# A change to a kernel

A Trainium2 kernel in raw Bass. Each change is traced through the code before it is run; then its result is given, and at the end why.

## The inputs

From the reference program:

~~~python
D_MODEL = 1024
BATCH = 1
SEQ = 128
DEPTH = 2
DEC_BATCH = 1
DEC_SEQ = 256
PAST_LEN = 128
GRID_W = 64
N_EVEN = (DEPTH + 1) // 2
N_ODD = DEPTH // 2
H_RET = 4
RET_DK = 128
RET_DV = 128
RET_W = H_RET * RET_DV
RET_CHUNK = 128
H_DIFF = 4
DIFF_QK = 64
DIFF_V = 128
DIFF_W = H_DIFF * DIFF_V
Q_BLOCK = 128
ROPE_BASE = 10000.0
HY_BANDS = 16
HY_EMB = 1 + 2 * HY_BANDS
HY_FH = 64
HY_DECAY_TARGET = 1e-2
HY_FAST = 0.3
HY_SLOW = 1.5
HY_SHIFT = 0.05
N_EXPERTS = 16
N_GROUPS = 4
TOP_K = 2
D_FF_EXPERT = 512
ALPHA = (2 * DEPTH) ** 0.25
BETA = (8 * DEPTH) ** -0.25
LN_EPS = 1e-5
kernel_name = 'hybrid_retention_diffattn_hyena_moe_diffusion_step'
~~~

The reference program's inputs, by name, type and shape:

~~~text
x_prompt: float32 [1, 128, 1024]
x_sample: float32 [1, 256, 1024]
cache_diff_k: float32 [1, 1, 128, 4, 128]
cache_diff_v: float32 [1, 1, 128, 4, 128]
state_ret_fwd: float32 [1, 1, 4, 128, 128]
state_ret_bwd: float32 [1, 1, 4, 128, 128]
c: float32 [1, 1024]
c_ctx: float32 [1024]
ada_w: float32 [2, 1024, 6144]
ada_b: float32 [2, 6144]
ln_w: float32 [2, 2, 1024]
ln_b: float32 [2, 2, 1024]
ev_w_in: float32 [1, 1024, 3584]
ev_w_out: float32 [1, 1024, 1024]
ret_decay_fwd: float32 [1, 4]
ret_decay_bwd: float32 [1, 4]
ret_gn_w: float32 [1, 512]
diff_lambda: float32 [1, 4, 64]
diff_subln_w: float32 [1, 128]
hy_w_in: float32 [1, 1024, 3072]
hy_conv_w: float32 [1, 3, 3072]
hy_conv_b: float32 [1, 3072]
hy_ffn_w1: float32 [1, 33, 64]
hy_ffn_b1: float32 [1, 64]
hy_ffn_w2: float32 [1, 64, 64]
hy_ffn_b2: float32 [1, 64]
hy_ffn_w3: float32 [1, 64, 2048]
hy_freq: float32 [1, 64]
hy_filter_bias: float32 [1, 1024]
hy_w_out: float32 [1, 1024, 1024]
router_w: float32 [1024, 16]
router_bias: float32 [16]
moe_w_gate: float32 [2, 16, 1024, 512]
moe_w_up: float32 [2, 16, 1024, 512]
moe_w_down: float32 [2, 16, 512, 1024]
~~~

## The kernel

This version passes the check below. Parts that the changes do not touch are left out, as marked.

~~~python
import math
from contextlib import ExitStack
import concourse.bass as bass
from concourse import mybir
import numpy as np
F32 = mybir.dt.float32
I32 = mybir.dt.int32
ACT = mybir.ActivationFunctionType
ALU = mybir.AluOpType
AX = mybir.AxisListType.X
P = 128
D = 1024
KT = D // P
NT = 3
T = NT * P
# ... lines 16 to 18 left out
NE = 16
NG = 4
FT = 4
BLK = 32
HALF = 256
MAX_BLOCKS = NE + 2 * T // BLK
# ... lines 25 to 32 left out
ROUND = 1.5 * 2.0 ** 23
# ... lines 34 to 36 left out
MOE_RING = 11
EXPERT_ORDER = [0, 1, 3, 4, 5, 6, 2, 7, 8, 9, 10, 11, 12, 13, 14, 15]
FIRST_PAIRS = {0: (3, 4), 1: (0, 1), 2: (6, 7), 3: (9, 10)}
FIRST_DOWNS = {0: 8, 1: 2, 2: 5}
def slots_of_places():
    pairs, downs, pair_from, down_from = dict(FIRST_PAIRS), dict(FIRST_DOWNS), {}, {}
    for n, place in enumerate(range(len(FIRST_PAIRS), len(EXPERT_ORDER))):
        pair_from[place] = EXPERT_ORDER[n]
        pairs[place] = pairs[pair_from[place]]
# ... lines 46 to 52 left out
STAGING = RING - 1
# ... lines 54 to 60 left out
BEFORE = (pair_chunks(0, 0) + pair_chunks(0, 1) + matrix_chunks("ev_in", 0, 3) + pair_chunks(0, 3) + matrix_chunks("ev_in", 3, 7)
# ... lines 62 to 68 left out
def ring_slots():
    experts = [slot for place in range(NE)
               for slot in (*PLACE_PAIR[place], PLACE_DOWN[place])]
    slots = [(i + 2) % STAGING for i in range(len(BEFORE))] + experts
    slots += [0, 1, 3, 4, 2, 0, 1, 3, 4, 2, 0, 1, 3, 4, 2, 0, 3, 4] + experts
    seen = [0] * MOE_RING
    held, full, before = [None] * MOE_RING, [], []
# ... lines 76 to 81 left out
SLOT, FULL, PREVIOUS = ring_slots()
K_ID, K_TRI, K_ONE, K_KEYG, K_KEYE, K_WF, K_LEFT, K_J, K_RANK, K_BEFORE, K_FOLD, K_IN, K_SLOT = 0, 128, 256, 384, 388, 404, 407, 408, 409, 422, 678, 694, 695
# ... lines 84 to 92 left out
def constants():
# ... lines 94 to 108 left out
    keep[:, K_IN] = i % BLK
    keep[:, K_SLOT:K_SLOT + 2 * BLK] = np.arange(2 * BLK)
# ... lines 111 to 140 left out
    for L in (CTX, T - CTX):
# ... lines 142 to 145 left out
        deltas = np.abs(np.linspace(math.log(1e-2) / 1.5, math.log(1e-2) / 0.3, D, dtype=np.float32)).astype(np.float64)
# ... lines 147 to 151 left out
def trunk_program(nc, a, out):
    ctx = ExitStack()
    with ctx:
        def sb(name, shape, dt=F32):
            return ctx.enter_context(nc.sbuf_tensor(name, shape, dt))
        def sem(name):
            return ctx.enter_context(nc.semaphore(name))
        ring = sb("ring", [P, RING, CHUNK])
        x = sb("x", [P, NT, D])
        whole = sb("arena", [P, HT_ROOM + 20480])
        hT = whole[:, 0:KT * T].rearrange("p (k t) -> p k t", t=T)
        arena = whole[:, HT_ROOM:HT_ROOM + 20480]
        keep = sb("keep", [P, K_N])
# ... lines 165 to 171 stand in the diff
        bank = [psum[:, i * 512:(i + 1) * 512] for i in range(8)]
        joined = psum[:, 2 * 512:8 * 512].rearrange("p (q t c) -> p t q c", q=4, t=NT)
        slots = nc.dram_tensor("slot_rows", [(MAX_BLOCKS + 4) * BLK, D], F32).ap()
        gates = nc.dram_tensor("gate_rows", [2, 2, 2, D], F32).ap()
        def at(off, *dims, rows=P, src=arena):
            n = math.prod(dims)
            v = src[0:rows, off:off + n]
            if len(dims) == 2:
                return v.rearrange("p (a b) -> p a b", b=dims[1])
            if len(dims) == 3:
                return v.rearrange("p (a b c) -> p a b c", b=dims[1], c=dims[2])
            return v
        top = [0]
        def tiny(*dims, rows=P):
            off = top[0]
            top[0] += math.prod(dims)
            return at(off, *dims, rows=rows, src=small)
        ident = keep[:, K_ID:K_ID + P]
# ... lines 190 to 195 left out
        condT = tiny(KT * 2 + 32)
        modT = tiny(48, 2)
        gn_w = tiny(512)
        slot_row = gn_w[:, 0:2 * BLK]
        last_sum, less_mean = gn_w[:, 304:306], gn_w[:, 306:308]
        ln_cols = gn_w[:, 2 * BLK:2 * BLK + 2 * KT]
# ... lines 202 to 217 left out
        ffn_cols = tiny(3, rows=FH)
        mod_rows = [ring[:, STAGING, q * HALF:(q + 1) * HALF] for q in range(6)]
        cond_rows = at(18432, P, rows=16)
        hy_rows = at(18560, P, rows=104)
# ... lines 222 to 234 left out
        zeros = at(18432, D, rows=BLK)
# ... lines 236 to 240 left out
        kz23 = at(2048, 2, 512, src=xf)
        ck_raw = at(2560, 512, src=xf)
        probs = at(7680, 2, 2, 384)
        adiff = at(14848, 2, 384)
# ... lines 245 to 251 stand in the diff
        act_T = at(4096, FT, BLK)
        slot_out = at(4224, HALF)
        sel_w, sel_w1 = at(4736, T), at(5120, T)
        token_slot, token_w = at(5632, 2, T), at(6400, 2, T)
        SPARE = 7168
        norm_scratch = at(8192, D)
# ... lines 258 to 264 left out
        w3 = [at(12288, 2, 512, rows=FH), at(1536, 2, 512, rows=FH, src=hf)]
        vT = at(15360, 2, T)
        dft = at(17408, DFT_N)
        feat = at(18688, T, rows=EMB)
        arg = at(16384, T, rows=FH)
        turns = at(16768, T, rows=FH)
        sinT = at(19072, T, rows=FH)
        w1 = at(9216, FH, rows=EMB)
        w2 = at(9344, FH, rows=FH)
        LN_ROWS = 14336
        TILE_ROWS = [((512, 1024), (1536, 4096), (2560, 4608), (5120, 6144)),
                     ((3072, 3584), (4096, 4608), (5120, 5632), (6144, 6656))]
        ROWS_DUE = [128, 160, 320]
        AFFINE_DUE = 192
        affine_w, affine_b = at(13312, D), at(14336, D)
# ... lines 280 to 285 stand in the diff
            return v.rearrange("p (q c) -> p q c", q=2)
        logit_parts = at(2048, T)
        def x_place(t, k):
# ... lines 289 to 301 left out
        in_slot, pick = at(19712, 2, NT, 2 * BLK), at(19456, NT, 2 * BLK)
        begins = at(5384, NE + 1)
# ... lines 304 to 315 left out
        eps_col = tiny(1)
        idle = tiny(1)
# ... lines 318 to 321 left out
        ring_full = [sem(f"ring_full{s}") for s in range(MOE_RING)]
# ... lines 323 to 327 left out
        ada_mm, mod_row, modT_mm, modT_rdy = sem("ada_mm"), sem("mod_row"), sem("modT_mm"), sem("modT_ready")
# ... lines 329 to 342 left out
        joined_mm, last_rows = sem("joined_mm"), sem("last_rows")
        weights_rdy, spread_mm, spread_act, passed = [sem(n) for n in ("weights_ready", "spread_mm", "spread_act", "passed")]
        x_again = sem("x_again")
# ... lines 346 to 356 stand in the diff
        hy_mm, hy_act, hy_dve = sem("hy_mm"), sem("hy_act"), sem("hy_dve")
        taps_in = [sem("taps_in0"), sem("taps_in1")]
        dft_in = sem("dft_in")
# ... lines 360 to 371 left out
            return BEFORE[n] if n < MOE0 else BETWEEN[n - HYBRID1]
        def chunk_at(*what):
            return BEFORE.index(what) if what in BEFORE else HYBRID1 + BETWEEN.index(what)
# ... lines 375 to 382 stand in the diff
                return proj_mm, NT * (c + 1)
            if name == "hy_in":
                return hy_mm, 4 * (c + 1)
            return mix_mm[0 if name == "ev_out" else 1], 2 * NT - 1 + c
        def full(n):
            return ring_full[SLOT[n]], FULL[n]
        def slot_of(n):
            s = SLOT[n]
# ... lines 391 to 396 stand in the diff
            return slot_of(n).rearrange("p (k n) -> p k n", k=FT)
        def pair_of(n):
# ... lines 399 to 404 stand in the diff
            src = src[bass.ds(e * rows, rows), :].rearrange("(p k) n -> p k n", p=P)
            dst = slot8(s + j) if j < 2 else slot4(s + j)
            sp.dma_start(dst, src).then_inc(ring_full[SLOT[s + j]], 16)
        block = ctx.enter_context(nc.Block())
# ... lines 409 to 415 left out
        def norm_gate_rows(pool):
            pool.wait_ge(gate_out[1], 64)
            for group in range(2):
                pool.dma_start(at(LN_ROWS + (2 + group) * D, D), gates[0, 1, group:group + 1, :].to_broadcast([P, D])).then_inc(lnrow_in, 16)
        def tile_row(n, kind, half):
            return at(TILE_ROWS[n // 2][kind][half], 512)
        def tile_rows(pool, n):
            l = n // 2
            pool.wait_ge(gate_out[n], 64)
            for kind, src in enumerate((gates[l, 0, 0:1, :], gates[l, 0, 1:2, :], a["ln_w"][l, 0:1, :], a["ln_b"][l, 0:1, :])):
                for half in range(2):
                    pool.dma_start(tile_row(n, kind, half), src[:, half * 512:half * 512 + 512].to_broadcast([P, 512])).then_inc(lnrow_in, 16)
        def pool_gates(pool, n):
            l, q = GATE_PAIRS[n]
            pool.wait_ge(mod_row, ADA_ORDER.index((l, q)) + 1)
            for j in range(4):
                pool.dma_start(gates[l, n % 2, :, j * HALF:j * HALF + HALF],
                               mod_rows[q][j * 32:j * 32 + 2, :]).then_inc(gate_out[n], 16)
        def pool_moe(pool, l):
            S = MS[l]
            pool.wait_ge(idx_rdy, l + 1)
            pool.wait_ge(htok_act, 6 * (l + 1))
            if l == 0:
                pool.wait_ge(zeroed, 16 * ZERO_DMAS)
            for r in range(2):
                for t in range(NT):
# ... lines 442 to 471 stand in the diff
                pool.dma_start(w3[half][:, k, :], a["hy_ffn_w3"][0][:, k * D + half * 512:k * D + half * 512 + 512]).then_inc(taps_in[half], 16)
            pool.dma_start(win[half], a["c_win"][:, half * 512:half * 512 + 512].rearrange("(t p) n -> p t n", p=P)).then_inc(taps_in[half], 16)
        ROPED = (QR, KR, QD, KD)
# ... lines 475 to 478 left out
        def act_ada(act, l, q, b):
            act.wait_ge(ada_mm, ADA_ORDER.index((l, q)) + 1)
            act.activation(mod_rows[q], b[:, 0:HALF], ACT.Copy).then_inc(mod_row, 1)
        def modulation_due(m):
            return 1 + max(COLUMN_PAIRS.index((m // 2, 3 * (m % 2) + i)) for i in range(2)) + (1 if m >= 2 else 0)
        def pe_condition(pe):
            pe.wait_ge(cond_act, 1)
            pe.transpose(bank[7][:, 0:16], cond_rows, ident[0:16, 0:16]).then_inc(condT_mm, 1)
            pe.wait_ge(condT_rdy, 1)
        def pe_ada(pe, l, q, b):
            chunks = [chunk_at("ada", l, 2 * q + odd) for odd in range(2)]
            for n in chunks:
                pe.wait_ge(*full(n))
            for k in range(KT):
                for j in range(4):
                    pe.matmul(b[32 * j:32 * j + 32, 0:HALF], condT[:, 2 * k:2 * k + 32], slot8(chunks[j // 2])[:, k, j % 2 * HALF:j % 2 * HALF + HALF],
                              start=k == 0, stop=False)
            for j in range(4):
                i = 12 * l + 2 * q + j // 2
# ... lines 498 to 503 stand in the diff
                last = pe.transpose(b[:, j * P:(j + 1) * P], mod_rows[q][:, j * P:(j + 1) * P], ident)
            last.then_inc(modT_mm, 1)
        def dve_ada_columns(dve, l, q, b):
# ... lines 507 to 513 left out
        def first_place(k, t):
            if t == 0:
                return bank[2 + k % 2][:, k // 2 * P:(k // 2 + 1) * P]
            at_column = k // 2 % 2 * 2 * P + (t - 1) * P
            return bank[4 + k % 2 * 2 + k // 4][:, at_column:at_column + P]
        def first_samples(k):
            return bank[4 + k % 2 * 2 + k // 4][:, k // 2 % 2 * 2 * P:(k // 2 % 2 + 1) * 2 * P]
        def pe_first_channels(pe):
            pe.wait_ge(x_in, 32)
            for k in range(KT):
                for t in range(NT):
                    last = pe.transpose(first_place(k, t), x[:, t, k * P:(k + 1) * P], ident)
                last.then_inc(xT_mm, 1)
        def pe_norm_channels(pe, t):
            pe.wait_ge(x_rdy, t + 1)
            for half in range(2):
                for k in range(4 * half, 4 * half + 4):
                    last = pe.transpose(norm_place(t, k), x[:, t, k * P:(k + 1) * P], ident)
                last.then_inc(xT_mm, 1)
        def pe_projections(pe):
            pe.wait_ge(hT_act, 1)
            pe.wait_ge(hT_dve, 1)
            for c in range(EV_CHUNKS):
                n = chunk_at("ev_in", 0, c)
                pe.wait_ge(*full(n))
# ... lines 539 to 541 left out
                for t in range(NT):
# ... lines 543 to 545 left out
                    for k in range(KT):
                        last = pe.matmul(bank[3 * (c % 2) + t], hT[:, k, t * P:(t + 1) * P], slot8(n)[:, k, :],
                                         start=k == 0, stop=k == KT - 1)
                    last.then_inc(proj_mm, 1)
                if c == 0:
                    pe.wait_ge(hy_in_s, 16 * 5)
                    pe.transpose(bank[7][:, 0:104], hy_rows, ident[0:104, 0:104]).then_inc(hyc_mm, 1)
                if c == 2:
                    pe_ada(pe, 0, 3, bank[6])
# ... lines 555 to 557 left out
        def pe_mixer(pe):
            pe.wait_ge(proj_act, act_proj_count(6))
            pe.wait_ge(proj_dve, dve_proj_count(6))
            for u in range(16):
# ... lines 562 to 564 left out
                for t in range(NT):
                    last = pe.transpose(bank[u % 8][:, t * P:(t + 1) * P], proj[:, t, c, (u % 4) * P:(u % 4 + 1) * P], ident)
# ... lines 567 to 569 left out
            for h in range(H):
                last = pe.transpose(bank[0][:, h * P:(h + 1) * P], ck_raw[:, h * P:(h + 1) * P], ident)
# ... lines 572 to 659 left out
        def pe_output(pe, l, n0, src):
            def output(t, half):
                pe.wait_ge(*full(n0 + half))
                for k in range(KT):
                    last = pe.matmul(bank[2 * t + half], src[:, k, t * P:(t + 1) * P], slot8(n0 + half)[:, k, :],
                                     start=k == 0, stop=k == KT - 1)
                last.then_inc(mix_mm[l], 1)
            def to_channels(t):
                for half in range(2):
                    pe.wait_ge(x_half, 2 * NT * l + 2 * t + half + 1)
                    for j in range(4):
                        k = 4 * half + j
                        last = pe.transpose(x_place(t, k), x[:, t, k * P:(k + 1) * P], ident)
# ... lines 673 to 695 left out
        def pe_moe(pe, l, first):
            S = MS[l]
# ... lines 698 to 702 left out
            for u in range(6):
                t, half = divmod(u, 2)
                for j in range(4):
                    last = pe.transpose(bank[u][:, j * P:(j + 1) * P], hT[:, 4 * half + j, t * P:(t + 1) * P], ident)
                last.then_inc(htok_mm, 1)
            pe.wait_ge(mask_rdy, l + 1)
            pe.wait_ge(htok_act, 6 * (l + 1))
# ... lines 710 to 714 left out
            last.then_inc(pos_mm, 1)
            def along_tokens(b, column):
                for t in range(NT):
                    last = pe.matmul(b[:, t * P:(t + 1) * P], column(t).to_broadcast([P, P]), ident, start=True, stop=True)
                return last
            def begin_sums(b):
                pe.matmul(b, tri[:, 0:1].to_broadcast([P, P]), keep[:, 0:512], start=True, stop=False)
            pe.wait_ge(weights_rdy, l + 1)
            for r in range(2):
                last = along_tokens(bank[1 + r], lambda t: wsel[:, r, t:t + 1])
            last.then_inc(spread_mm, 1)
            for b in bank[3:]:
                begin_sums(b)
            pe.wait_ge(idx_rdy, l + 1)
            pe.wait_ge(spread_act, 2 * l + 1)
            for r, b in ((0, bank[2]), (1, bank[0])):
                last = along_tokens(b, lambda t: slot_f[:, r * NT + t:r * NT + t + 1])
            last.then_inc(spread_mm, 1)
            pe.wait_ge(table_rdy, l + 1)
# ... lines 734 to 744 stand in the diff
            def gate_and_up(s, k):
                both = pair_of(s)
                for q in range(4):
                    last = pe.matmul(bank[0][q * BLK:(q + 1) * BLK, 0:HALF], slot_inT[:, k, :],
                                     both[:, :, k, q * P:(q + 1) * P], start=k == 0, stop=k == KT - 1)
                return last
            def down(s, f):
                for q in range(4):
                    last = pe.matmul(bank[1][q * BLK:(q + 1) * BLK, 0:HALF], act_T[:, f, :],
                                     slot4(s + 2)[:, f, q * HALF:(q + 1) * HALF], start=f == 0, stop=f == FT - 1)
                return last
            def add_to_tokens(turn, closing=False):
                for t in range(NT):
# ... lines 758 to 760 left out
                    for q in range(4):
                        rows = slice(q * BLK, (q + 1) * BLK)
                        half = NT * q + t
                        last = pe.matmul(joined[:, t, q, :], sel_w[rows, t * P:(t + 1) * P], slot_out[rows, :], start=False,
# ... lines 765 to 768 left out
            def block_of_expert(b, s):
                pe.wait_ge(S["rowT"], b + 1)
                for k in range(KT):
                    if k == KT - 1:
                        pe.wait_ge(S["evac_dve"], b + 1)
                        pe.wait_ge(S["evac_act"], b + 1)
                        pe.wait_ge(S["sel"], b + 1)
                    last = gate_and_up(s, k)
                last.then_inc(S["gu_mm"], 1)
                add_to_tokens(b + 1)
                pe.wait_ge(S["act"], b * 2 + 1)
                pe.wait_ge(*full(s + 2))
# ... lines 781 to 784 left out
                down(s, 3).then_inc(S["down_mm"], 1)
            for i, place in enumerate(EXPERT_ORDER):
                n = first + 3 * place
                if i:
                    after = pe.value_load(table[0:1, begin_of[i + 2]:begin_of[i + 2] + 1], min_val=i + 2, max_val=MAX_BLOCKS) if i + 1 < NE else None
                for j in range(2):
                    pe.wait_ge(*full(n + j))
                with pe.Fori(begin, end) as b:
                    block_of_expert(b, n)
                begin, end = end, after
            blocks = pe.value_load(table[0:1, NE:NE + 1], min_val=NE, max_val=MAX_BLOCKS)
            pe.wait_ge(S["evac_dve"], blocks + 1)
            pe.wait_ge(S["evac_act"], blocks + 1)
            pe.wait_ge(S["sel"], blocks + 1)
            pe.wait_ge(S["rowT"], blocks + 1)
            pe.sem_inc(passed, 1)
            add_to_tokens(blocks + 1, closing=True).then_inc(joined_mm, 1)
        def pe_hyena(pe):
            pe.wait_ge(hT_act, 4 + 2)
            pe.wait_ge(hT_dve, 4 + 3)
            for c in range(HY_T):
                n = chunk_at("hy_in", 0, c // 4)
                pe.wait_ge(*full(n))
# ... lines 808 to 815 left out
                for k in range(KT):
                    last = pe.matmul(bank[c % 3][:, 0:T], slot8(n)[:, k, (c % 4) * P:(c % 4 + 1) * P], hT[:, k, :],
# ... lines 818 to 913 left out
            def link(ins):
                count[0] += 1
                ins.then_inc(s, 1)
                eng.wait_ge(s, count[0])
# ... lines 918 to 946 left out
        def act_norm(act, link):
# ... lines 948 to 953 left out
            act.activation(sd[:, 0:1], last_sum[:, 0:1], ACT.Sqrt, bias=eps_col, scale=1.0 / D).then_inc(ln_sd, 1)
            def normal(t):
                if t:
                    act.wait_ge(ln_var, t + 1)
                    act.activation(sd[:, t:t + 1], mv[:, t, 1:2], ACT.Sqrt, bias=eps_col, scale=1.0).then_inc(ln_sd, 1)
# ... lines 959 to 973 left out
        def act_last(act, link):
            for t in range(NT):
                act.wait_ge(ln_var, NT + t + 1)
                if t < 2:
# ... lines 978 to 980 left out
                    act.activation(sd[:, t:t + 1], last_sum[:, t:t + 1], ACT.Sqrt, bias=eps_col, scale=1.0 / D).then_inc(ln_sd, 1)
                else:
                    act.activation(sd[:, t:t + 1], mv[:, t, 1:2], ACT.Sqrt, bias=eps_col, scale=1.0).then_inc(ln_sd, 1)
        def act_tiles(act, n):
            l, m = n // 2, n + 1
            scale, shift = mod_cols(m)
            def root(t):
                act.wait_ge(tile_var, NT * l + t + 1)
                act.activation(sd[:, t:t + 1], mv[:, t, 1:2], ACT.Sqrt, bias=eps_col, scale=1.0).then_inc(tile_sd, 1)
# ... lines 990 to 1009 left out
            act.activation(logit_parts, bank[6][:, 0:T], ACT.Copy).then_inc(parts_act, 1)
# ... lines 1011 to 1064 left out
        def dve_last(dve, link):
            g, w, b = at(LN_ROWS, 2, D), at(LN_ROWS + 2 * D, D), at(LN_ROWS + 3 * D, D)
# ... lines 1067 to 1081 left out
            def norm(t):
                dve.wait_ge(ln_sd, NT + t + 1)
                link(dve.reciprocal(rstd[:, t:t + 1], sd[:, t:t + 1]))
                for part in ([slice(0, D)] if t < 2 else [slice(0, 512), slice(512, D)]):
# ... lines 1086 to 1088 left out
                    else:
                        link(dve.scalar_tensor_tensor(xp, xp, mv[:, t, 0:1], w[:, part], ALU.subtract, ALU.mult))
# ... lines 1091 to 1097 left out
        def dve_tiles(dve, link, n):
# ... lines 1099 to 1103 left out
            for t in range(NT):
# ... lines 1105 to 1115 left out
                for half, xh in enumerate(halves):
                    link(dve.scalar_tensor_tensor(xh, xh, mv[:, t, 0:1], tile_row(n, 2, half), ALU.subtract, ALU.mult))
# ... lines 1118 to 1124 left out
            last.then_inc(tile_dve, 1)
        def act_moe(act, l):
            S = MS[l]
            act.wait_ge(rlog_mm, l + 1)
# ... lines 1129 to 1136 stand in the diff
            last.then_inc(spread_act, 1)
            act.wait_ge(spread_mm, 2 * l + 2)
            for r, b in ((0, bank[2]), (1, bank[0])):
                last = act.activation(token_slot[:, r, :], b[:, 0:T], ACT.Copy)
            last.then_inc(spread_act, 1)
            act.wait_ge(table_rdy, l + 1)
            act.sem_inc(S["evac_act"], 1)
            blocks = act.value_load(table[0:1, NE:NE + 1], min_val=NE, max_val=MAX_BLOCKS)
            with act.Fori(0, blocks) as b:
                act.wait_ge(S["gu_mm"], b + 1)
# ... lines 1147 to 1152 stand in the diff
            dve.wait_ge(router_in, 32)
            link(dve.tensor_tensor(sel, score, router_b.rearrange("p (o e) -> p o e", o=1).to_broadcast([P, NT, NE]), ALU.add))
            s4 = sel.rearrange("p t (g q) -> p (t g) q", q=4)
            dve.tensor_tensor(hi2, s4[:, :, 0:4:2], s4[:, :, 1:4:2], ALU.max)
# ... lines 1157 to 1162 left out
            def first_max(o, src, key, n):
                link(dve.tensor_reduce(rmx, src, AX, ALU.max))
                mb = rmx.rearrange("p (t o) -> p t o", o=1).to_broadcast([P, NT, n])
                link(dve.tensor_tensor(o, src, mb, ALU.is_equal))
                link(dve.tensor_tensor(o, o, key.rearrange("p (o e) -> p o e", o=1).to_broadcast([P, NT, n]), ALU.mult))
# ... lines 1168 to 1173 left out
            link(dve.tensor_tensor(selm.rearrange("p t (g q) -> p (t g) q", q=4), s4,
                                   pen.rearrange("p (g o) -> p g o", o=1).to_broadcast([P, NT * NG, 4]), ALU.add))
# ... lines 1176 to 1179 left out
            dve.tensor_tensor(mask, oh0, oh1, ALU.add).then_inc(mask_rdy, 1)
# ... lines 1181 to 1188 left out
            dve.wait_ge(pos_mm, l + 1)
            tot = bank[0][:, NT * NE:(NT + 1) * NE]
            key = keep[:, K_KEYE:K_KEYE + NE]
            link(dve.tensor_scalar(blk, tot, 1.0 / BLK, 0.5 - 0.5 / BLK, ALU.mult, ALU.add))
            dve.scalar_tensor_tensor(weight, tot, float(NE), key, ALU.mult, ALU.add)
            link(dve.tensor_scalar(blk, blk, ROUND, None, ALU.add))
            link(dve.tensor_scalar(blk, blk, ROUND, 1.0, ALU.subtract, ALU.max))
            def along(v, n, m=SORTED):
                return v.rearrange("p (o e) -> p o e", o=1).to_broadcast([P, n, m])
            def across(v, n, m=SORTED):
                return v.rearrange("p (e o) -> p e o", o=1).to_broadcast([P, n, m])
# ... lines 1200 to 1208 left out
            link(dve.tensor_reduce(begins[:, 0:NE], full_square, AX, ALU.add))
            dve.tensor_tensor(begins[:, NE:NE + 1], begins[:, NE - 1:NE], nblk[:, NE - 1:NE], ALU.add)
            dve.tensor_copy(base[:, 0:FIRST], begins[:, 0:FIRST])
            link(dve.tensor_tensor(square, at_place.rearrange("p a e -> p e a"), along(begins[:, FIRST:NE], SORTED), ALU.mult))
            link(dve.tensor_reduce(base[:, FIRST:NE], square, AX, ALU.add))
            pos = bank[0][:, 0:NT * NE].rearrange("p (t e) -> p t e", e=NE)
            link(dve.scalar_tensor_tensor(soff, along(base, NT, NE), float(BLK), pos, ALU.mult, ALU.add))
            both = oh01.rearrange("p r t e -> p r (t e)")
            link(dve.tensor_tensor(eq2.rearrange("p r t e -> p r (t e)"), both,
                                   soff.rearrange("p t e -> p (t e)").rearrange("p (o n) -> p o n", o=1).to_broadcast([P, 2, NT * NE]), ALU.mult))
            link(dve.tensor_reduce(slot_f, eq2.rearrange("p r t e -> p (r t) e"), AX, ALU.add))
            dve.tensor_copy(idx[:, :], slot_f).then_inc(idx_rdy, 1)
            dve.tensor_copy(table[0:1, :], begins[0:1, :]).then_inc(table_rdy, 1)
            dve.wait_ge(ck_in, 64)
# ... lines 1223 to 1233 stand in the diff
            dve.tensor_copy(order[0:1, FIRST:NE], places[0:1, FIRST:NE]).then_inc(order_rdy, 1)
            dve.tensor_copy(block_slot, keep[:, K_IN:K_IN + 1])
            dve.memset(slot_out, 0.0)
            link(dve.memset(sel_w, 0.0))
            dve.sem_inc(S["sel"], 1)
            dve.sem_inc(S["evac_dve"], 1)
            dve.wait_ge(table_rdy, l + 1)
            blocks = dve.value_load(table[0:1, NE:NE + 1], min_val=NE, max_val=MAX_BLOCKS)
            def rows_to_channels(rows):
                dve.transpose(slot_inT.rearrange("p k s -> p (k s)"), rows).then_inc(S["rowT"], 1)
            def gated(b, half):
                up = bank[0][:, P:2 * P].rearrange("p (r f) -> p f r", f=FT)[:, 2 * half:2 * half + 2, :]
                two = slice(2 * half, 2 * half + 2)
                dve.tensor_tensor(act_rows[:, two, :], silu_g[:, two, :], up, ALU.mult).then_inc(S["gated"], 1)
# ... lines 1248 to 1256 stand in the diff
                gated(b, 0)
                gated(b, 1)
                dve.wait_ge(S["row_rdy"], b + 1)
                rows_to_channels(slot_in)
                dve.wait_ge(S["down_mm"], b + 1)
                dve.tensor_copy(slot_out[0:2 * BLK, :], bank[1][0:2 * BLK, 0:HALF]).then_inc(S["evac_dve"], 1)
# ... lines 1263 to 1267 left out
                dve.tensor_scalar(block_slot, block_slot, float(BLK), None, ALU.add).then_inc(S["sel_step"], 1)
                dve.wait_ge(S["sel_step"], b * 2 + 2)
        @block.sync
        def _(sp):
            for dst, src in ((cond_rows[0:8, :], a["c_ctx"].rearrange("(k p) -> k p", p=P)),
                             (cond_rows[8:16, :], a["c"][0].rearrange("(k p) -> k p", p=P)), (keep[:, :], a["c_keep"][:, 0:K_N])):
                sp.dma_start(dst, src).then_inc(first_in, 16)
            sp.wait_ge(bias_zero, 1)
            sp.dma_start(ada_bias[0:24, :], a["ada_b"].rearrange("l (c n) -> (l c) n", n=512)).then_inc(first_in, 16)
            def load(n):
                before = PREVIOUS[n]
                if before is not None and MOE0 <= before < HYBRID1:
# ... lines 1280 to 1286 stand in the diff
                    sp.wait_ge(MS[layer]["gu_mm"], ends)
                else:
                    sp.wait_ge(MS[layer]["down_mm"], ends)
            def load_moe(layer, first):
                for e in (1, 2, 0):
                    if e == 2 and layer == 0:
                        sp.wait_ge(cT_mm, KT)
                        sp.wait_ge(out_done, 16 * OUT_DMAS)
                    if e == 2 and layer == 1:
                        sp.wait_ge(inv_dve, KT)
                        sp.wait_ge(lnrow_in, ROWS_DUE[2])
                    for j in range(3):
                        n = first + 3 * e + j
                        if SLOT[n] == STAGING:
                            sp.wait_ge(modT_mm, (COLUMN_PAIRS.index((0, 4)) + 1, len(COLUMN_PAIRS))[layer])
                            sp.wait_ge(gate_out[2 * layer], 64)
                            sp.wait_ge(gate_out[2 * layer + 1], 64)
                        elif SLOT[n] < STAGING:
                            sp.wait_ge(*used(PREVIOUS[n]))
                        expert_matrix(sp, layer, e, first + 3 * e, j)
                sp.wait_ge(htok_mm, 6 * (layer + 1))
# ... lines 1308 to 1315 stand in the diff
                sp.wait_ge(order_rdy, layer + 1)
                for place in range(FIRST, NE):
                    e = sp.value_load(order[0:1, place:place + 1], min_val=FIRST, max_val=NE - 1)
                    for j in range(3):
                        if j == 2:
                            expert_through(layer, DOWN_FROM[place], 2)
                        elif j == 0:
                            expert_through(layer, PAIR_FROM[place], 0)
                        expert_matrix(sp, layer, e, first + 3 * place, j)
# ... lines 1325 to 1330 left out
            sp.wait_ge(gate_out[3], 64)
            expert_through(1, NE - 2, 2)
            for group in range(2):
                sp.dma_start(at(LN_ROWS + group * D, D), gates[1, 1, group:group + 1, :].to_broadcast([P, D])).then_inc(last_rows, 16)
            for k, name in enumerate(("ln_w", "ln_b")):
                sp.dma_start(at(LN_ROWS + (2 + k) * D, D), a[name][1, 1:2, :].to_broadcast([P, D])).then_inc(last_rows, 16)
            for t in range(2):
                sp.wait_ge(x_rdy, NT + t + 1)
                sp.dma_start(out[0][0] if t == 0 else out[1][0, 0:P, :], x[:, t, :]).then_inc(x_out, 16)
            for half in range(2):
                sp.wait_ge(x_rdy, NT + 3 + half)
                sp.dma_start(out[1][0, P:2 * P, half * 512:half * 512 + 512], x[:, 2, half * 512:half * 512 + 512]).then_inc(x_out, 16)
            sp.wait_ge(x_out, 16 * 4)
            sp.wait_ge(out_done, 16 * OUT_DMAS)
        @block.gpsimd
        def gpsimd_program(pool):
            pool.wait_ge(*full(chunk_at("ada", 0, 3)))
            for dst, src in ((decay[:, 0:H], a["ret_decay_fwd"].to_broadcast([P, H])),
                             (decay[:, H:2 * H], a["ret_decay_bwd"].to_broadcast([P, H])),
                             (lam_in.rearrange("p a b -> p (a b)"), a["diff_lambda"].rearrange("o a b -> o (a b)").to_broadcast([P, 256])),
                             (subln, a["diff_subln_w"].to_broadcast([P, P]))):
                pool.dma_start(dst, src).then_inc(const_in, 16)
            pool.dma_start(mixc, a["c_mix"]).then_inc(mixc_in, 16)
            pool.dma_start(gn_w, a["ret_gn_w"].to_broadcast([P, 512])).then_inc(const_in, 16)
# ... lines 1355 to 1361 left out
            pool.dma_start(router_b, a["router_bias"].rearrange("(o e) -> o e", o=1).to_broadcast([P, NE])).then_inc(router_in, 16)
# ... lines 1363 to 1368 left out
            rows = slots.rearrange("(b r) n -> r b n", r=BLK)
            for b in range(0, MAX_BLOCKS + 4, ZERO_STEP):
                pool.dma_start(rows[:, b:b + ZERO_STEP, :],
                               zeros.rearrange("p (o n) -> p o n", o=1).to_broadcast([BLK, ZERO_STEP, D])).then_inc(zeroed, 16)
# ... lines 1373 to 1397 left out
            pool.dma_start(affine_w, a["ln_w"][0, 1:2, :].to_broadcast([P, D])).then_inc(lnrow_in, 16)
            pool.dma_start(affine_b, a["ln_b"][0, 1:2, :].to_broadcast([P, D])).then_inc(lnrow_in, 16)
# ... lines 1400 to 1408 left out
            pool.wait_ge(x_half, 4 * NT)
            pool_moe(pool, 1)
        @block.tensor
# ... lines 1412 to 1420 stand in the diff
            pe_mixer(pe)
            pe_moe(pe, 0, MOE0)
            pe.wait_ge(ck_in, 64)
            pe.transpose(bank[1][:, 0:2 * KT], ln_col_rows, ident[0:2 * KT, 0:2 * KT]).then_inc(hyc_mm, 1)
            pe_ada(pe, 1, 1, bank[0])
# ... lines 1426 to 1432 left out
        @block.scalar
        def scalar_program(act):
# ... lines 1435 to 1457 left out
            for c in range(EV_CHUNKS):
                for t in range(1 if c in ROPED else NT):
                    act.wait_ge(proj_mm, NT * c + t + 1)
                    act.activation(proj[:, t, c, :], bank[3 * (c % 2) + t], ACT.Silu if c == GR else ACT.Copy).then_inc(proj_act, 1)
                if c == 2:
                    act_ada(act, 0, 3, bank[6])
            for u in range(0, 17, 2):
                act.wait_ge(qkT_mm, u + 1)
                if u < 16:
                    act.activation(QKT[u // 4][1][:, u % 4, :], bank[u % 8][:, 0:T], ACT.Copy).then_inc(qkT_act, 1)
                else:
                    act.activation(ckT.rearrange("p h t -> p (h t)"), bank[0], ACT.Copy).then_inc(qkT_act, 1)
            for s in range(2):
                act.wait_ge(kv_mm, s + 1)
                act.wait_ge(zeroed, 16 * ZERO_DMAS)
                act.activation(s_out[:, s].rearrange("p h e -> p (h e)"), bank[3 + s], ACT.Copy).then_inc(kv_act, 1)
            for t in range(NT):
                act.wait_ge(ret_var, t + 1)
                act.activation(hsd_[:, t, :], hmv[:, t, :, 1], ACT.Sqrt, bias=eps_col, scale=1.0).then_inc(ret_sd, 1)
                act.wait_ge(ret_rs, t + 1)
# ... lines 1478 to 1497 left out
            def deviation(t):
                act.activation(hsd_[:, t, :], hmv[:, t, :, 0], ACT.Sqrt, bias=eps_col, scale=1.0 / P).then_inc(att_sd, 1)
# ... lines 1500 to 1504 left out
            for u in range(12):
# ... lines 1506 to 1509 left out
                act.activation(adT[:, u % 2, 0:n], bank[4][:, 0:n], ACT.Copy).then_inc(daT, 1)
# ... lines 1511 to 1520 left out
            for k in range(0, KT, 2):
                act.wait_ge(cT_mm, k + 1)
                act.activation(hT[:, k, :], bank[k][:, 0:T], ACT.Copy).then_inc(cT_act, 1)
# ... lines 1524 to 1539 left out
            for half in range(2):
                for t in range(NT):
                    act.wait_ge(ut_mm, NT * half + t + 1)
                    act.activation(u_tok[:, t, :], bank[4 + t], ACT.Copy).then_inc(ut_act, 1)
                act_ada(act, 1, 3 if half else 4, bank[6 if half else 7])
                for m in range(NT):
                    for comp in range(2):
                        act.wait_ge(sp_mm, 2 * (NT * half + m) + comp + 1)
                        act.activation(spec[:, comp, m, :], bank[2 + comp], ACT.Copy, scale=keep[:, K_WF + m:K_WF + m + 1]).then_inc(sp_act, 1)
# ... lines 1549 to 1553 left out
        def vector_program(dve):
            link = chain(dve, dve_chain, [0])
            dve.memset(ada_bias[:, :], 0.0).then_inc(bias_zero, 1)
# ... lines 1557 to 1583 left out
            dve.tensor_tensor(lg, lgt[:, 3, :], is0, ALU.subtract).then_inc(tab_dve, 1)
# ... lines 1585 to 1621 left out
            for s, (kz, t) in enumerate(KZ):
                dve.tensor_tensor(kz.rearrange("p (h d) -> p h d", h=H), proj[:, t, KR, :].rearrange("p (h d) -> p h d", h=H),
                                  zeta[:, s % 2, :].rearrange("p (h o) -> p h o", o=1).to_broadcast([P, H, P]), ALU.mult).then_inc(kz_dve, 1)
# ... lines 1625 to 1639 left out
            def ret_scales(t):
# ... lines 1641 to 1650 left out
                dve.scalar_tensor_tensor(hmv[:, t, :, 0], hmv[:, t, :, 0], -1.0, hrs[:, t, :], ALU.mult, ALU.mult).then_inc(ret_rs, 1)
# ... lines 1652 to 1727 left out
            def window_taps(u):
# ... lines 1729 to 1739 left out
                dve.tensor_tensor(b, tmp, b, ALU.subtract).then_inc(tap_dve, 1)
# ... lines 1741 to 1792 left out
~~~

## The check

Each version is built for the chip and then run in the instruction-level simulator with its race detector on. The run must end, and the outputs must be finite and agree with the reference within bounds. A version can fail by a data race, a semaphore race, a deadlock, NaN or inf, wrong values, a read of memory that it has not written, or a refusal by the build. The simulator fills memory that was never written with NaN and refuses most reads of bytes that still belong to an earlier tile.

## Change 1, to the kernel above

~~~diff
--- before.py
+++ after.py
@@ -165,7 +165,6 @@
         small = sb("small", [P, 1760])
         idx = sb("idx", [P, 2 * NT], I32)
         table = sb("table", [1, NE + 1], I32)
-        trips = sb("trips", [1, 1], I32)
         order = sb("order", [1, NE], I32)
         ada_bias = sb("ada_bias", [P, 512])
         psum = ctx.enter_context(nc.psum_tensor("psum", [P, 8 * 512], F32))
@@ -245,7 +244,7 @@
         adT = at(15616, 2, 384)
         h_tok = at(0, NT, D)
         slot_in = at(19456, 2 * P)
-        slot_ahead = [at(19712, 2 * P), at(4480, 2 * P)]
+        slot_ahead = at(19712, 2 * P)
         slot_inT = at(19968, KT, BLK)
         silu_g = at(20224, FT, BLK)
         act_rows = at(20352, FT, BLK)
@@ -280,6 +279,8 @@
         unread = ring[:, 1, 0:D]
         def norm_place(t, k):
             return bank[2 + 2 * t + k // 4][:, k % 4 * P:(k % 4 + 1) * P]
+        def by_k(v):
+            return v.rearrange("p (k s) -> p k s", k=KT)
         def join_place(t, half):
             return joined[:, t, 2 * half:2 * half + 2, :]
         def two_parts(v):
@@ -346,11 +347,11 @@
         tile_var, tile_sd, x_half, xT_half = [sem(n) for n in ("tile_var", "tile_sd", "x_half", "xT_half")]
         tile_act, tile_dve, parts_mm, parts_act = [sem(n) for n in ("tile_act", "tile_dve", "parts_mm", "parts_act")]
         rlog_mm, rscore, htok_mm, htok_act = [sem(n) for n in ("rlog_mm", "rscore", "htok_mm", "htok_act")]
-        mask_rdy, pos_mm, table_rdy, idx_rdy, trips_rdy, order_rdy, zeroed, scattered, ret_rs = [sem(n) for n in (
-            "mask_ready", "pos_mm", "table_ready", "idx_ready", "trips_ready", "order_ready", "zeroed", "scattered", "ret_scales")]
+        mask_rdy, pos_mm, table_rdy, idx_rdy, order_rdy, zeroed, scattered, ret_rs = [sem(n) for n in (
+            "mask_ready", "pos_mm", "table_ready", "idx_ready", "order_ready", "zeroed", "scattered", "ret_scales")]
         pick_rdy, pick_mm = sem("pick_ready"), sem("pick_mm")
         MS = [{n: sem(f"{n}_{layer}") for n in (
-            "row_in0", "row_in1", "row_rdy", "rowT", "gu_mm", "silu", "gated", "act", "down_mm", "evac_dve", "evac_act",
+            "row_in", "row_rdy", "rowT", "gu_mm", "silu", "gated", "act", "down_mm", "evac_dve", "evac_act",
             "sel_step", "sel", "first_added")} for layer in range(2)]
         fmm, farg, fsin = sem("filter_mm"), sem("filter_arg"), sem("filter_sin")
         hyc_mm, hyc = sem("hycols_mm"), sem("hycols")
@@ -375,8 +376,11 @@
         def chunk_src(n):
             name, layer, c = chunk_of(n)
             return cols(a[{"ada": "ada_w", "ev_in": "ev_w_in", "ev_out": "ev_w_out", "hy_in": "hy_w_in", "hy_out": "hy_w_out"}[name]][layer], c)
+        FIRST_CHUNKS = range(4)
         def used(n):
             name, layer, c = chunk_of(n)
+            if n in FIRST_CHUNKS:
+                return ada_mm, 2
             if name == "ada":
                 return ada_mm, ADA_ORDER.index((layer, c // 2)) + 1
             if name == "ev_in":
@@ -391,6 +395,8 @@
             if s >= 9:
                 return whole[:, (s - 9) * CHUNK:(s - 8) * CHUNK]
             return ring[:, s, :] if s < RING else at(SPARE + (s - RING) * CHUNK, CHUNK)
+        def first_pair_rows(n):
+            return slot_of(n).rearrange("p (k n) -> p k n", k=2)
         def slot8(n):
             return slot_of(n).rearrange("p (k n) -> p k n", k=KT)
         def slot4(n):
@@ -399,6 +405,8 @@
             s = SLOT[n]
             two = whole[:, 0:2 * CHUNK] if s == 9 else ring[:, s:s + 2, :].rearrange("p w c -> p (w c)") if s < RING else at(SPARE + (s - RING) * CHUNK, 2 * CHUNK)
             return two.rearrange("p (w k n) -> p w k n", w=2, k=KT)
+        def rows_in(queue, layer, block):
+            queue.dma_start(slot_ahead, slots[bass.ds(block * BLK, BLK), :].rearrange("s (g c) -> g s c", g=4)).then_inc(MS[layer]["row_in"], 16)
         def expert_matrix(sp, layer, e, s, j):
             src = a[("moe_w_gate", "moe_w_up", "moe_w_down")[j]][layer].rearrange("e d f -> (e d) f")
             rows = D if j < 2 else 512
@@ -442,30 +450,19 @@
                     pool.indirect_dma_start(slots[:, :], bass.IndirectOffsetOnAxis(ap=idx[:, r * NT + t:r * NT + t + 1], axis=0),
                                             h_tok[:, t, :], None).then_inc(scattered, 16)
             pool.wait_ge(table_rdy, l + 1)
-            pool.wait_ge(trips_rdy, l + 1)
-            pairs = pool.value_load(trips[0:1, 0:1], min_val=NE // 2 + 1, max_val=MAX_BLOCKS // 2 + 1)
-            pool.wait_ge(order_rdy, l + 1)
-            pool.wait_ge(scattered, 16 * 6 * (l + 1))
-            def rows_ahead(block, odd):
-                pool.dma_start(slot_ahead[odd], slots[bass.ds(block * BLK, BLK), :].rearrange("s (g c) -> g s c", g=4)).then_inc(S[f"row_in{odd}"], 16)
-            rows_ahead(2, 0)
-            rows_ahead(3, 1)
-            with pool.Fori(1, pairs) as pair:
-                for odd in range(2):
-                    pool.wait_ge(S[f"row_in{odd}"], pair * 16)
-                    pool.wait_ge(S["rowT"], pair * 2 + odd)
-                    pool.tensor_tensor(idle, eps_col, eps_col, ALU.add)
-                    pool.tensor_copy(slot_in, slot_ahead[odd]).then_inc(S["row_rdy"], 1)
-                    pool.wait_ge(S["row_rdy"], pair * 2 + odd)
-                    rows_ahead(pair * 2 + (odd + 2), odd)
+            blocks = pool.value_load(table[0:1, NE:NE + 1], min_val=NE, max_val=MAX_BLOCKS)
+            with pool.Fori(2, blocks + 2) as b:
+                pool.wait_ge(S["row_in"], b * 16 - 16)
+                pool.wait_ge(S["rowT"], b)
+                pool.tensor_tensor(idle, eps_col, eps_col, ALU.add)
+                pool.tensor_copy(by_k(slot_in), slot_ahead.rearrange("p (s k) -> p k s", k=KT)).then_inc(S["row_rdy"], 1)
             if l == 0:
                 before_last = pool.value_load(table[0:1, NE - 1:NE], min_val=NE - 1, max_val=MAX_BLOCKS)
                 pool.wait_ge(S["down_mm"], before_last)
                 pool.tensor_tensor(idle, eps_col, eps_col, ALU.add).then_inc(pool_chain, 1)
                 pool.wait_ge(pool_chain, 2)
                 norm_gate_rows(pool)
-            for odd in range(2):
-                pool.wait_ge(S[f"row_in{odd}"], pairs * 16)
+            pool.wait_ge(S["row_in"], blocks * 16 + 16)
             pool.tensor_tensor(rows_over[:, l:l + 1], eps_col, eps_col, ALU.add)
         def hy_half_loads(pool, half):
             for k in range(2):
@@ -498,6 +495,24 @@
                 last = pe.matmul(b[32 * j:32 * j + 32, 0:HALF], ident[:, i:i + 1].to_broadcast([P, 32]),
                                  ada_bias[:, j % 2 * HALF:j % 2 * HALF + HALF], start=False, stop=True)
             last.then_inc(ada_mm, 1)
+        def pe_first_ada(pe):
+            for q in range(2):
+                for j in range(4):
+                    i = 2 * q + j // 2
+                    pe.matmul(bank[q][32 * j:32 * j + 32, 0:HALF], ident[:, i:i + 1].to_broadcast([P, 32]),
+                              ada_bias[:, j % 2 * HALF:j % 2 * HALF + HALF], start=True, stop=False)
+            for n in FIRST_CHUNKS:
+                pe.wait_ge(*full(n))
+                for q in range(2):
+                    for k in (2 * n, 2 * n + 1):
+                        for j in range(4):
+                            at_column = q * D + j * HALF
+                            last = pe.matmul(bank[q][32 * j:32 * j + 32, 0:HALF], condT[:, 2 * k:2 * k + 32],
+                                             first_pair_rows(n)[:, k % 2, at_column:at_column + HALF], start=False, stop=k == KT - 1)
+                    if n == FIRST_CHUNKS[-1]:
+                        last.then_inc(ada_mm, 1)
+                if n == FIRST_CHUNKS[-2]:
+                    pe_first_channels(pe)
         def pe_ada_columns(pe, l, q, b):
             pe.wait_ge(mod_row, ADA_ORDER.index((l, q)) + 1)
             for j in range(2):
@@ -734,11 +749,15 @@
             begin_of = EXPERT_ORDER + [NE]
             begin, end, after = 0, *[pe.value_load(table[0:1, begin_of[i]:begin_of[i] + 1], min_val=i, max_val=MAX_BLOCKS) for i in (1, 2)]
             pe.wait_ge(pick_rdy, l + 1)
-            for block in range(2):
+            for k in range(KT):
                 for t in range(NT):
-                    for g in range(4):
-                        last = pe.matmul(bank[1][g * BLK:(g + 1) * BLK, block * HALF:(block + 1) * HALF], pick[:, t, block * BLK:(block + 1) * BLK],
-                                         h_tok[:, t, g * HALF:(g + 1) * HALF], start=t == 0, stop=t == NT - 1)
+                    last = pe.matmul(bank[1][:, k * BLK:(k + 1) * BLK], h_tok[:, t, :].rearrange("p (c k) -> p k c", k=KT)[:, k, :],
+                                     pick[:, t, 0:BLK], start=t == 0, stop=t == NT - 1)
+            last.then_inc(pick_mm, 1)
+            for t in range(NT):
+                for g in range(4):
+                    last = pe.matmul(bank[1][g * BLK:(g + 1) * BLK, HALF:2 * HALF], pick[:, t, BLK:2 * BLK],
+                                     h_tok[:, t, g * HALF:(g + 1) * HALF], start=t == 0, stop=t == NT - 1)
             last.then_inc(pick_mm, 1)
             pe.wait_ge(spread_act, 2 * l + 2)
             begin_sums(bank[2])
@@ -1129,8 +1148,7 @@
             act.activation(score.rearrange("p t e -> p (t e)"), bank[7][:, 0:NT * NE], ACT.Sigmoid).then_inc(rscore, 1)
             for u in range(6):
                 act.wait_ge(htok_mm, 6 * l + u + 1)
-                act.activation(h_tok[:, u // 2, :].rearrange("p (g k s) -> p g s k", g=4, k=KT)[:, u % 2 * 2:u % 2 * 2 + 2],
-                               bank[u].rearrange("p (g s k) -> p g s k", g=2, k=KT), ACT.Copy).then_inc(htok_act, 1)
+                act.activation(h_tok[:, u // 2, u % 2 * 512:u % 2 * 512 + 512], bank[u], ACT.Copy).then_inc(htok_act, 1)
             act.wait_ge(spread_mm, 2 * l + 1)
             for r in range(2):
                 last = act.activation(token_w[:, r, :], bank[1 + r][:, 0:T], ACT.Copy)
@@ -1147,6 +1165,8 @@
                 act.activation(silu_g, bank[0][:, 0:P].rearrange("p (r f) -> p f r", f=FT), ACT.Silu).then_inc(S["silu"], 1)
                 act.wait_ge(S["down_mm"], b + 1)
                 act.activation(slot_out[2 * BLK:4 * BLK, :], bank[1][2 * BLK:4 * BLK, 0:HALF], ACT.Copy).then_inc(S["evac_act"], 1)
+                act.wait_ge(S["row_rdy"], b + 2)
+                rows_in(act, l, b + 3)
         def dve_moe(dve, link, l):
             S = MS[l]
             dve.wait_ge(rscore, l + 1)
@@ -1223,11 +1243,6 @@
             link(dve.tensor_tensor(in_slot.rearrange("p r t s -> p (r t) s"), slot_f.rearrange("p (n o) -> p n o", o=1).to_broadcast([P, 2 * NT, 2 * BLK]),
                                    slot_row.rearrange("p (o s) -> p o s", o=1).to_broadcast([P, 2 * NT, 2 * BLK]), ALU.is_equal))
             dve.tensor_tensor(pick, in_slot[:, 0], in_slot[:, 1], ALU.add).then_inc(pick_rdy, 1)
-            pairs_f = at(5402, 1)
-            link(dve.tensor_scalar(pairs_f, begins[:, NE:NE + 1], 0.5, 0.75, ALU.mult, ALU.add))
-            link(dve.tensor_scalar(pairs_f, pairs_f, ROUND, None, ALU.add))
-            link(dve.tensor_scalar(pairs_f, pairs_f, ROUND, None, ALU.subtract))
-            dve.tensor_copy(trips[0:1, :], pairs_f[0:1, :]).then_inc(trips_rdy, 1)
             link(dve.tensor_tensor(square, at_place, along(key[:, FIRST:NE], SORTED), ALU.mult))
             link(dve.tensor_reduce(places[:, FIRST:NE], square, AX, ALU.add))
             link(dve.tensor_scalar(places[:, FIRST:NE], places[:, FIRST:NE], -1.0, float(NE), ALU.mult, ALU.add))
@@ -1248,9 +1263,10 @@
                 dve.wait_ge(S["gated"], b * 2 + (half + 1))
                 dve.transpose(act_T[:, two, :].rearrange("p f s -> p (f s)"),
                               act_rows[:, two, :].rearrange("p f s -> p (f s)")).then_inc(S["act"], 1)
-            dve.wait_ge(pick_mm, l + 1)
-            rows_to_channels(bank[1][:, 0:HALF])
-            dve.tensor_copy(slot_in, bank[1][:, HALF:2 * HALF]).then_inc(S["row_rdy"], 1)
+            dve.wait_ge(pick_mm, 2 * l + 1)
+            dve.tensor_copy(slot_inT.rearrange("p k s -> p (k s)"), bank[1][:, 0:HALF]).then_inc(S["rowT"], 1)
+            dve.wait_ge(pick_mm, 2 * l + 2)
+            dve.tensor_copy(by_k(slot_in), bank[1][:, HALF:2 * HALF].rearrange("p (s k) -> p k s", k=KT)).then_inc(S["row_rdy"], 1)
             dve.wait_ge(spread_act, 2 * l + 2)
             with dve.Fori(0, blocks) as b:
                 dve.wait_ge(S["silu"], b + 1)
@@ -1280,7 +1296,11 @@
                     expert_through(0, (before - MOE0) // 3, (before - MOE0) % 3)
                 elif before is not None:
                     sp.wait_ge(*used(before))
-                sp.dma_start(slot8(n), chunk_src(n)).then_inc(ring_full[SLOT[n]], 16)
+                if n in FIRST_CHUNKS:
+                    rows = a["ada_w"][0][n * 2 * P:(n + 1) * 2 * P, 0:2 * D].rearrange("(k p) n -> p k n", p=P)
+                    sp.dma_start(first_pair_rows(n), rows).then_inc(ring_full[SLOT[n]], 16)
+                else:
+                    sp.dma_start(slot8(n), chunk_src(n)).then_inc(ring_full[SLOT[n]], 16)
             def expert_through(layer, e, j):
                 ends = sp.value_load(table[0:1, bass.ds(NEXT_PLACE[e], 1)], min_val=1, max_val=MAX_BLOCKS)
                 if j < 2:
@@ -1308,8 +1328,8 @@
                 expert_matrix(sp, layer, 3, first + 9, 0)
                 sp.wait_ge(table_rdy, layer + 1)
                 sp.wait_ge(scattered, 16 * 6 * (layer + 1))
-                sp.wait_ge(pick_mm, layer + 1)
-                sp.wait_ge(MS[layer]["row_in0"], 16)
+                sp.wait_ge(pick_mm, 2 * layer + 2)
+                rows_in(sp, layer, 2)
                 expert_matrix(sp, layer, 3, first + 9, 1)
                 expert_through(layer, DOWN_FROM[3], 2)
                 expert_matrix(sp, layer, 3, first + 9, 2)
@@ -1412,9 +1432,7 @@
         def tensor_program(pe):
             pe.wait_ge(first_in, 16 * 4)
             pe_condition(pe)
-            pe_ada(pe, 0, 0, bank[0])
-            pe_first_channels(pe)
-            pe_ada(pe, 0, 1, bank[1])
+            pe_first_ada(pe)
             pe_ada_columns(pe, 0, 0, bank[0])
             pe_ada_columns(pe, 0, 1, bank[1])
             pe_projections(pe)
~~~

### Trace

**Step 1. The hunks.**
- `trips` and `trips_rdy` go. `slot_ahead` becomes one buffer, arena 19712..19968. `by_k` is a new view.
- `row_in0/1` become `row_in`.
- `used`, `first_pair_rows` and `load` give chunks 0..3 a row-wise layout, released by `ada_mm` 2.
- `rows_in` is a DMA issued from SP (block 2) and ACT (blocks b+3). The Pool loop runs one block per trip.
- `pe_first_ada` interleaves pairs 0 and 1 in banks 0 and 1.
- The pick matmuls are reshaped in bank 1 with two `pick_mm` increments. `h_tok` is stored in natural order.
- DVE copies `slot_inT` straight from bank 1, then permutes into `slot_in`.
- SP issues block 2's rows after `pick_mm` 2*layer+2.

**Step 2. First ada chunks.** BEFORE starts with pairs (0,0) and (0,1), so n = 0..3. A slot of 4096 words is k=2 by n=2048. Chunk 3 holds rows 768..1023, so k is 6 and 7, and `condT[:, 14:46]` stays inside its 48 columns. Column `q * D + j * HALF` equals the old chunk 2q + j//2, half j%2. Does the accumulation survive? Each bias matmul has start=True in its own bank and quadrant, j selecting the quadrant. All later ones have start=False, and no other start touches banks 0 and 1, since `pe_first_channels` writes banks 2..7. By the Trainium skill's PSUM page, a clear covers only the bank and the quadrants written. The sums are right. `ada_mm` reaches 1 after q=0 and 2 after q=1, matching the readers.

**Step 3. Could that stall?** `used(0)` now needs `ada_mm` 2, and PE waits `x_in` 32 before chunk 3. If x's DMA sat behind load(5) on one queue, that would be a cycle. Those issue lines are left out, so nothing is concluded here.

**Step 4. Layout of the first block.** `h_tok` holds column c at c. For k, the stationary view selects columns 8c+k, c = 0..127, and the moving operand is `pick[:, t, 0:BLK]`. So bank 1 at [c, k*32+slot] is h[slot, 8c+k]. The weights use `(p k) n -> p k n`, row 8p+k, so a plain copy to `slot_inT` is right. Three matmuls complete each k's group before the next start. That start clears bits, not data, so earlier columns stay.

**Step 5. Layout of later blocks.** The second group puts h[slot, g*256+c] at partition g*32+slot, column 256+c. `by_k` makes it [k, s] with c = 8s+k. The 32x32 transposes give partition g*32+s, k, slot: column 8p+k again. Pool's copy does the same from `slot_ahead`, and its operands are all SBUF. DVE's copy has one PSUM input. Layout holds.

**Step 6. The row pipeline.** SP's `rows_in(sp, layer, 2)` brings `row_in` to 16. Pool b=2 waits 16 and `rowT` 2 (the initial copy plus DVE trip 0), copies, and `row_rdy` becomes 2. ACT trip 0 waits `row_rdy` 2 and loads block 3, so `row_in` becomes 32. Pool b=3 waits 32 and `rowT` 3. Middle, b=10: Pool waits 144, which comes from ACT trip 7 loading block 10, after `row_rdy` 9. For the last of 40 blocks: Pool b=41 waits 640 and `rowT` 41, the initial copy plus 40 trips. ACT trip 39 waits `row_rdy` 41 and loads block 42, inside 44 blocks. `row_in` ends at 656, which is `blocks * 16 + 16`. Only one load is in flight at a time, so no increments mix, and each load overwrites `slot_ahead` only after Pool's copy has completed. DVE's trip b transpose needs `row_rdy` b+1 and not ACT's later load, so no cycle forms.

**Step 7. Removed waits.** Pool no longer waits `scattered`; SP does before block 2, and ACT's loads follow through `row_in` and `row_rdy`. The removed `trips_rdy` and `order_rdy` waits kept rows off `in_slot` (19712..20096). Its reader is the `pick` addition, which precedes `pick_rdy`, hence `pick_mm`, hence SP's DMA. Whether `square` lies in that range is in left-out lines, and no finding is drawn from it.

**Step 8. Reuse by DVE.** `slot_in` at 19456 overlies `pick` (19456..19648), and its write waits `pick_mm` 2l+2, when PE has finished reading `pick`. `slot_inT` at 19968 overlies only the tail of `in_slot`, already read ahead of `pick_rdy`. In SBUF the split wait is sound.

**Step 9. The split wait in PSUM.** Does 2l+1 order everything in bank 1? PE's first group ends with `last.then_inc(pick_mm, 1)`. The next PE instructions, with no wait between, are
`pe.matmul(bank[1][g * BLK:(g + 1) * BLK, HALF:2 * HALF], ...)`,
twelve matmuls over g = 0..3, touching every quadrant of bank 1. DVE meanwhile does
`dve.wait_ge(pick_mm, 2 * l + 1)`
`dve.tensor_copy(slot_inT..., bank[1][:, 0:HALF])`,
reading 128 partitions of bank 1. For l=0 DVE is released at value 1, exactly as the second group begins. Nothing makes PE wait for this copy: its first later link to DVE is `rowT` in the expert block, after the second group. Nothing makes DVE wait for the second group: the 2l+2 wait comes after the copy.

The bytes are disjoint, columns 0..255 against 256..511, but one bank is 512 fp32. The Trainium skill's PSUM page states that a TensorE write and a VectorE read in one bank and quadrant at once collide even at disjoint columns, raising `PSUM_COLLISION` and giving mostly wrong read data. The old code waited for the single increment after all pick matmuls, which closed this. The printed block loop keeps its two concurrent evacuations of bank 1 in separate quadrants (rows 0..63 and 64..127), an escape not available here.

**Step 10. Remaining places.** PE's first `down` writes bank 1 only after `S["act"]`, which DVE raises after both initial copies. Before the pick matmuls, ACT's read of bank 1 into `token_w` is closed by PE's `spread_act` 2l+1 wait. At layer 1 the `pick_mm` waits are 3 and 4, reached by four increments in total, and the same bank 1 overlap repeats.

**Step 11. Weighing.** Layouts, counters and the row pipeline hold on the printed lines. The unordered PE write and DVE read of bank 1 in all four quadrants exists on every run and is met first in layer 0. The forecast is a failure by PSUM bank conflict. The remaining doubt is whether the detector objects when the columns are disjoint.

Verdict before the run: it fails with a data race (chance of passing: 15 in 100).

### Result

The version failed with a data race.

~~~text
PsumBankConflict: PSUM bank conflict (core 0): DVE READ(psum) and the earlier PE WRITE(psum) both use PSUM bank 1, partitions 0-31, and nothing orders them: the earlier instruction is PE instruction #866 and engine DVE is only synchronized with PE instructions through #857.
Prior Instruction I-2641 :  PE Matmult out=[dt.float32@psum_set+768:[[4096, 32], [1, 256]]] in=[dt.float32@arena_set+6144:[[24576, 128], [1, 256]], dt.float32@arena_set+23712:[[24576, 128], [1, 32]]] start_tensor_calc=False stop_tensor_calc=True tile_size=(128, 32) tile_position=(0, 0) 
Current Instruction I-7790 : DVE TensorCopy wait:S[pick_mm]>=1 out=[dt.float32@arena_set+24064:[[24576, 128], [1, 256]]] in=[dt.float32@psum_set+512:[[4096, 128], [1, 256]]]  update:S[rowT_0]++1
~~~

## Trying a fix

Step 9 found this fault. DVE I-7790 reads bank 1 from psum+512 after `pick_mm` 1, synchronized only through PE #857; PE #866 (I-2641) is the second group's t=2, g=0 matmul at psum+768. The first copy needs the second increment.

~~~diff
--- before.py
+++ after.py
@@ -1264,7 +1264,6 @@
                 dve.transpose(act_T[:, two, :].rearrange("p f s -> p (f s)"),
                               act_rows[:, two, :].rearrange("p f s -> p (f s)")).then_inc(S["act"], 1)
-            dve.wait_ge(pick_mm, 2 * l + 1)
+            dve.wait_ge(pick_mm, 2 * l + 2)
             dve.tensor_copy(slot_inT.rearrange("p k s -> p (k s)"), bank[1][:, 0:HALF]).then_inc(S["rowT"], 1)
-            dve.wait_ge(pick_mm, 2 * l + 2)
             dve.tensor_copy(by_k(slot_in), bank[1][:, HALF:2 * HALF].rearrange("p (s k) -> p k s", k=KT)).then_inc(S["row_rdy"], 1)
             dve.wait_ge(spread_act, 2 * l + 2)
~~~

Both DVE copies now follow all pick matmuls, and PE writes bank 1 again only after `S["act"]`, which DVE raises after both copies. The total of `pick_mm` stays four, and neither pick group waits for DVE, so no cycle forms. The main risk is a hidden fault: SP now fills `slot_ahead` without the old `order_rdy` wait, and where `square` lies is left out. That leaves moderate doubt. Chance of passing: 77 in 100.

The patched version failed with a data race.

~~~text
RaceCondition: Single-core race (core 0)
WRITE(small) without proper synchronization with prior op WRITE(small) which is Pool instruction #163, but this WRITE is only synchronized with Pool instructions through #161.
Prior Instruction I-1497 :  PL TensorTensor wait:S[rowT_0]>=R[Pool_Pool_pool_moe_fori_1486_i_snap_1489] out=[dt.float32@small_set+1716:[[1760, 128], [1, 1]]] in=[dt.float32@small_set+1715:[[1760, 128], [1, 1]], dt.float32@small_set+1715:[[1760, 128], [1, 1]]] op=AluOpType.add 
Current Instruction I-1513 :  PL TensorTensor wait:S[down_mm_0]>=R[Pool_tmp_load_table_1503] out=[dt.float32@small_set+1716:[[1760, 128], [1, 1]]] in=[dt.float32@small_set+1715:[[1760, 128], [1, 1]], dt.float32@small_set+1715:[[1760, 128], [1, 1]]] op=AluOpType.add  update:S[pool_chain]++1
Prior Instruction Traceback:
  File 
~~~

### A second try, on top of the first

The first fault is gone: the bank 1 message no longer appears, and a fault it hid now shows. Both writes in the new message are Pool's, to `idle` at small+1716. I-1497, Pool #163, waits `rowT` in the row loop; I-1513 follows the loop, waits `down_mm` and increments `pool_chain`. Within the loop each copy's `row_rdy` releases ACT's next `rows_in`, whose `row_in` orders Pool's next trip. The last trip, b = blocks + 1, has no next. The `before_last` count of `down_mm` orders nothing against it. Change 1 dropped the old `pool.wait_ge(S["row_rdy"], pair * 2 + odd)`. One wait after the loop restores it: DVE's initial increment plus the copies for b = 2 to blocks + 1 make blocks + 1.

~~~diff
--- before.py
+++ after.py
@@ -457,4 +457,5 @@
                 pool.tensor_tensor(idle, eps_col, eps_col, ALU.add)
                 pool.tensor_copy(by_k(slot_in), slot_ahead.rearrange("p (s k) -> p k s", k=KT)).then_inc(S["row_rdy"], 1)
+            pool.wait_ge(S["row_rdy"], blocks + 1)
             if l == 0:
                 before_last = pool.value_load(table[0:1, NE - 1:NE], min_val=NE - 1, max_val=MAX_BLOCKS)
~~~

The wait counts the last Pool copy, which follows the last loop write of `idle`, so the later write is ordered behind both. The count blocks + 1 is exactly the layer's total and the last increment is Pool's own, already issued, so no deadlock is added. In layer 1 the wait is harmless. Layer 0's row loop has now run; what remains is a hidden fault in its end, in left-out reuse of the arena, or in layer 1. Chance of passing: 81 in 100.

The patched version passed the check.

The pass confirms that both races are gone in the simulator; the patched version was not run on a chip. The patch cures the bank fault with real order, giving up the early `slot_inT` copy. The second wait orders equal writes to `idle`, and holds back `norm_gate_rows` until the last row copy, as before the change. It was not tested alone. "neither pick group waits for DVE" is false: both follow `pe.wait_ge(pick_rdy, l + 1)`, which DVE raises before its copies.

## Why change 1 failed

The deciding rule is in the Trainium skill's PSUM page: a TensorE write and a VectorE read on one bank and quadrant at once collide even at disjoint columns. Before the change, a single increment after all pick matmuls protected these lines. On a chip, overlap would raise the error and mostly corrupt the read data. Chip timing was not run.

The second fault has its own rule: two Pool compute writes to the same bytes need a completion wait or an explicit drain between them for the detector, even though one engine issues both. A wait on a semaphore supplies that order only when the counted increments come after the first write. In the loop the next row load carried that order; past the last trip only the dropped `row_rdy` wait did. Both writes to `idle` store the same sum, so no wrong value is expected from this race.

The trace in hindsight. The forecast was right, and by the real cause. Step 9 decided it: value 1 releases DVE while twelve unguarded matmuls write all four quadrants of bank 1.

The trace missed the second fault. Step 7 lists removed waits but leaves out Pool's own `row_rdy` wait, and step 6 follows the rows and `slot_ahead`, not the writes to `idle`. Recounted, the figures of step 6 hold: 40 blocks at most, `row_in` ending at 656 and `rowT` 41. So do the `pick_mm` waits of 3 and 4 in step 10.

Steps 3 and 7 left points open on left-out lines: the queue order of x's load, and where `square` lies. The patched version does not touch those parts, and it meets neither a hang nor a race. Step 11's doubt, whether the detector objects at disjoint columns, is settled by the first message: it does. Step 10's repeat at layer 1 was not reached by the failing version; the same edit removes the overlap there too.

To carry over. When one completion increment after a run of matmuls is split so that a reader starts earlier, check which PSUM bank and quadrants the remaining matmuls write. Disjoint columns of the bank being read do not separate a TensorE write from a VectorE read. When a wait inside a loop is dropped because the next trip supplies the order, check what supplies it after the last trip.
